# A change to a kernel

A Trainium2 kernel in Tile for eight cores. Each change is traced through the code before it is run; then its result is given, and at the end why.

## The inputs

From the reference program:

~~~python
D_MODEL = 1024
BATCH = 1
SEQ = 512
DEPTH = 2
CHUNK = 64
N_EVEN = (DEPTH + 1) // 2
N_ODD = DEPTH // 2
D_MIX = D_MODEL
D_A = D_MIX // 2
A_HEADS = 8
A_HEAD_DIM = D_A // A_HEADS
A_CONV = 4
LRU_C = 8.0
D_B = D_MIX // 2
B_GROUPS = 8
B_GROUP_DIM = D_B // B_GROUPS
SGU_BLOCK = 128
N_HEADS = 16
HEAD_DIM = D_MODEL // N_HEADS
N_PREV_CHUNKS = 8
BAND = (N_PREV_CHUNKS + 1) * CHUNK
MAX_REL = 256
N_REL = 2 * MAX_REL + 1
D_FF = 2752
FFN_CONV = 3
EPS = 1e-6
NEG_INF = -1e30
kernel_name = "hybrid_rglru_sgu_bandattn_convffn"
~~~

The reference program's inputs, by name, type and shape, before any split over the cores:

~~~text
x: bfloat16 [1, 512, 1024]
norm_ab: bfloat16 [1, 1024]
w_in_ab: bfloat16 [1, 1024, 2048]
lru_conv_w: bfloat16 [1, 4, 512]
lru_conv_b: bfloat16 [1, 512]
lru_gate_r_w: bfloat16 [1, 8, 64, 64]
lru_gate_r_b: bfloat16 [1, 512]
lru_gate_i_w: bfloat16 [1, 8, 64, 64]
lru_gate_i_b: bfloat16 [1, 512]
lru_lambda: bfloat16 [1, 512]
sgu_ln_g: bfloat16 [1, 512]
sgu_ln_b: bfloat16 [1, 512]
sgu_w: bfloat16 [1, 8, 128, 128]
sgu_b: bfloat16 [1, 8, 128]
w_out_ab: bfloat16 [1, 1024, 1024]
norm_attn: bfloat16 [1, 1024]
w_qkv: bfloat16 [1, 1024, 3072]
rel_bias: bfloat16 [1, 16, 513]
w_o: bfloat16 [1, 1024, 1024]
norm_ffn: bfloat16 [2, 1024]
ffn_w_up: bfloat16 [2, 1024, 5504]
ffn_conv_w: bfloat16 [2, 3, 5504]
ffn_conv_b: bfloat16 [2, 5504]
ffn_w_down: bfloat16 [2, 2752, 1024]
norm_final: bfloat16 [1024]
~~~

## The kernel

This version passes the check below. Parts that the changes do not touch are left out, as marked.

~~~python
from concourse import mybir
import concourse.bass as bass
from concourse.masks import make_identity
ALL8 = ("core_a", "core_b", "hbm")
GROUPS = [list(range(8))]
PIECES = [(0, 256), (256, 512)]
T = 512
KT = 8
FF = 344
FFT = [128, 128, 88]
PAD = 4
LRU_C = 8.0
EPS = 1e-6
BF = mybir.dt.bfloat16
F16 = mybir.dt.float16
F32 = mybir.dt.float32
F32R = mybir.dt.float32r
I32 = mybir.dt.int32
AF = mybir.ActivationFunctionType
ALU = mybir.AluOpType
AX = mybir.AxisListType
def input_shard_spec():
# ... lines 23 to 42 left out
class K:
    def __init__(self, tc, ins, outs):
        self.tc = tc
        self.nc = tc.nc
        self.ins = {k: v[:] for k, v in ins.items()}
        self.out = outs[0]
    def rstd(self, out, ms):
        self.nc.gpsimd.tensor_tensor(out, ms, self.powc[:, 0:1].broadcast_to(list(ms.shape)), ALU.pow)
    def row_bcast(self, rb, j, rstd):
        nc = self.nc
        s, e = PIECES[j]
        n = e - s
        nt = n // 128
        dg = self.work.tile([128, nt, 128], F32R, tag="dg", name="dg")
        psb = self.ps.tile([128, n], F32, tag="misc", bufs=3, name="psb")
        for t in range(nt):
            nc.vector.tensor_scalar(dg[:, t, :], self.ident[:], rstd[:, t : t + 1], None, ALU.mult)
            nc.tensor.matmul(
                psb[:, t * 128 : (t + 1) * 128], lhsT=self.ones_r[:], rhs=dg[:, t, :], start=True, stop=True
            )
        nc.scalar.copy(rb[:, PAD + s : PAD + e], psb[:])
    def load(self):
        nc, ins = self.nc, self.ins
        W = self.wpool
        dma = nc.sync.dma_start
        x = ins["x"][0]
        self.xin = W.tile([128, 4, 1024], BF, name="xin")
        self.w_in = W.tile([128, KT, 256], BF, name="w_in")
        self.w_in16 = W.tile([128, KT, 256], F16, name="w_in16")
        self.w_out = W.tile([128, KT, 128], BF, name="w_out")
        self.w_o = W.tile([128, KT, 128], BF, name="w_o")
        self.w_qkv = W.tile([128, KT, 3, 128], BF, name="w_qkv")
        self.w_up = [W.tile([128, KT, 2, FF], BF, name=f"w_up{l}") for l in range(2)]
        self.w_dn = [W.tile([128, 3, KT, 128], BF, name=f"w_dn{l}") for l in range(2)]
        self.xs = W.tile([128, 4, 128], BF, name="xs")
        self.prA = W.tile([16, 128], BF, name="prA")
        self.prB = W.tile([52, 128], BF, name="prB")
        self.gates = W.tile([65, 2, 64], BF, name="gates")
        self.sguw = W.tile([128, 128], BF, name="sguw")
        self.bsrow = W.tile([1, 128], BF, name="bsrow")
        self.lnb_b = W.tile([128, 64], BF, name="lnb_b")
        self.relraw = W.tile([2, 513], BF, name="relraw")
        self.reltab = W.tile([2, 640], BF, name="reltab")
        self.relr = W.tile([128, 2, 512], BF, name="relr")
        self.relw = W.tile([128, 2, 512], BF, name="relw")
        prA, prB = self.prA, self.prB
        for t in range(4):
            nc.scalar.dma_start(out=self.xin[:, t, :], in_=x[t * 128 : (t + 1) * 128, :])
        nc.vector.memset(prA[:], 0.0)
        nc.vector.memset(prB[:], 0.0)
        pid = nc.sync.partition_id()
        wi = ins["w_in_ab"][0]
        for g, src in enumerate((0, 2, 1, 3)):
            dma(
                out=self.w_in[:, :, g * 64 : (g + 1) * 64],
                in_=wi[:, bass.ds(pid * 64 + 512 * src, 64)].rearrange("(t p) c -> p t c", p=128),
            )
        g = nc.gpsimd.dma_start
        g(out=prA[0:8, :], in_=ins["norm_ab"][0].rearrange("(k p) -> k p", p=128))
        g(out=prA[8:12, 0:64], in_=ins["lru_conv_w"][0])
        g(out=prA[12:13, 0:64], in_=ins["lru_conv_b"])
        g(out=prA[13:14, 0:64], in_=ins["lru_lambda"])
        g(out=prA[14:15, 64:128], in_=ins["sgu_ln_g"])
        g(out=self.gates[0:64, 0, :], in_=ins["lru_gate_r_w"][0, 0])
        g(out=self.gates[0:64, 1, :], in_=ins["lru_gate_i_w"][0, 0])
        g(out=self.gates[64:65, 0, :], in_=ins["lru_gate_r_b"])
        g(out=self.gates[64:65, 1, :], in_=ins["lru_gate_i_b"])
        g(out=self.sguw[:], in_=ins["sgu_w"][0, 0])
        g(out=self.bsrow[:], in_=ins["sgu_b"][0])
        g(out=self.lnb_b[:], in_=ins["sgu_ln_b"].broadcast_to([128, 64]))
        dma(
            out=self.xs[:],
            in_=x[:, bass.ds(pid * 128, 128)].rearrange("(t p) c -> p t c", p=128),
        )
        dma(out=prB[48:49, :], in_=ins["norm_attn"])
        dma(out=prB[49:51, :], in_=ins["norm_ffn"])
        dma(out=prB[51:52, :], in_=ins["norm_final"].unsqueeze(0))
        wo = ins["w_out_ab"][0]
        dma(out=self.w_out[0:64, :, :], in_=wo[0:512, :].rearrange("(r p) c -> p r c", p=64))
        dma(out=self.w_out[64:128, :, :], in_=wo[512:1024, :].rearrange("(r p) c -> p r c", p=64))
        cw = ins["ffn_conv_w"].rearrange("l k (g c) -> (l k g) c", g=2)
        cb = ins["ffn_conv_b"].rearrange("l (g c) -> (l g) c", g=2)
        for t in range(3):
            off = pid * FF + t * 128
            dma(out=prB[t * 12 : t * 12 + 12, 0 : FFT[t]], in_=cw[:, bass.ds(off, FFT[t])])
            dma(out=prB[36 + t * 4 : 40 + t * 4, 0 : FFT[t]], in_=cb[:, bass.ds(off, FFT[t])])
        def ffn_up(l):
            for t in range(2):
                o = 2752 * t
                dma(
                    out=self.w_up[l][:, :, t, :],
                    in_=ins["ffn_w_up"][l, :, bass.ds(pid * FF + o, FF)].rearrange("(t p) c -> p t c", p=128),
                )
        def ffn_dn(l):
            wd = ins["ffn_w_down"][l].rearrange("(r q) c -> q r c", q=FF)
            for t in range(3):
                dma(
                    out=self.w_dn[l][0 : FFT[t], t, :, :],
                    in_=wd[t * 128 : t * 128 + FFT[t], :, :],
                )
        ffn_up(0)
        dma(out=self.relraw[:], in_=ins["rel_bias"][0])
# ... lines 145 to 154 left out
        scr = nc.dram_tensor("rel_scratch", [2, 640], BF)
        dma(out=scr[:, 0:639], in_=self.reltab[:, 0:639])
        for h in range(2):
            dma(out=self.relr[:, h, :], in_=bass.AP(scr, h * 640, [[1, 128], [1, 512]]))
        dma(out=self.w_o[:], in_=ins["w_o"][0].rearrange("(r p) c -> p r c", p=128))
        ffn_up(1)
        ffn_dn(1)
    def prep(self):
        nc = self.nc
        W = self.wpool
        self.ident = W.tile([128, 128], BF, name="ident")
        make_identity(nc, self.ident[:])
        self.ident16 = W.tile([128, 128], F16, name="ident16")
        nc.gpsimd.tensor_copy(self.ident16[:], self.ident[:])
        self.powc = W.tile([128, 2], F32, name="powc")
        nc.gpsimd.memset(self.powc[:, 0:1], -0.5)
        nc.gpsimd.memset(self.powc[:, 1:2], 0.5)
        self.ones = W.tile([128, 128], BF, name="ones")
        nc.gpsimd.memset(self.ones[:], 1.0)
        self.mean1 = W.tile([128, 1], BF, name="mean1")
        nc.gpsimd.memset(self.mean1[:], 1.0 / 1024)
        self.ones_r = W.tile([128, 128], F32R, name="ones_r")
        nc.gpsimd.memset(self.ones_r[:].bitcast(F32), 1.0)
        self.xT = W.tile([128, KT, PAD + T], BF, name="xT")
        nc.gpsimd.memset(self.xT[:, :, 0:PAD], 0.0)
        self.rb = [W.tile([128, PAD + T], F32, name=f"rb{i}") for i in range(2)]
        for b in self.rb:
            nc.gpsimd.memset(b[:, 0:PAD], 0.0)
        self.ac = W.tile([65, T], F16, name="ac")
        nc.gpsimd.memset(self.ac[64:65, :], 1.0)
        for st in range(2):
            nc.gpsimd.memset(self.x_recv[st][0][:, :, 0:1], 0.0)
    def prep2(self):
        nc = self.nc
        W = self.wpool
        pst = self.ps.tile([128, 16], BF, tag="misc", bufs=3, name="pst")
        nc.tensor.transpose(pst[:], self.prA[:], self.ident[0:16, 0:16])
        self.pa = W.tile([128, 16], F32, name="pa")
        nc.vector.tensor_copy(self.pa[:], pst[:])
        pa = self.pa
        for k in range(KT):
            nc.vector.tensor_scalar(self.w_in16[:, k, :], self.w_in[:, k, :], pa[:, k : k + 1], None, ALU.mult)
        nc.scalar.preload_act_table_set("natural_log_exp_and_others")
        sp = W.tile([64, 8], F32, name="sp")
        lam = pa[0:64, 13:14]
        nc.vector.tensor_scalar(sp[:, 0:1], lam, -1.0, None, ALU.mult)
        nc.vector.tensor_tensor(sp[:, 3:4], lam, sp[:, 0:1], ALU.min)
        nc.vector.tensor_scalar(sp[:, 4:5], sp[:, 0:1], 0.0, None, ALU.max)
        nc.scalar.activation(sp[:, 1:2], sp[:, 3:4], AF.Exp)
        nc.scalar.activation(sp[:, 2:3], sp[:, 1:2], AF.Ln, bias=1.0)
        nc.vector.tensor_tensor(sp[:, 6:7], sp[:, 4:5], sp[:, 2:3], ALU.add)
        nc.vector.tensor_scalar(sp[:, 5:6], sp[:, 6:7], 0.5 * LRU_C * 0.5, None, ALU.mult)
        nc.scalar.preload_act_table_set("gelu_apprx_tanh_and_others")
        self.sp = sp
        psw = self.ps.tile([128, 128], BF, tag="misc", bufs=3, name="psw")
        nc.tensor.transpose(psw[:], self.sguw[:], self.ident[:])
        self.swT = W.tile([128, 128], BF, name="swT")
        nc.vector.tensor_copy(self.swT[:], psw[:])
        nc.vector.memset(self.swT[64:128, 0:64], 0.0)
        psc = self.ps.tile([128, 128], F32, tag="misc", bufs=3, name="psc")
        nc.tensor.matmul(psc[64:128, :], lhsT=self.lnb_b[:], rhs=self.swT[:], start=True, stop=False)
        nc.tensor.matmul(
            psc[64:128, :], lhsT=self.ones[0:1, 0:64], rhs=self.bsrow[:], start=False, stop=True
        )
        self.sguC = W.tile([128, 128], F32, name="sguC")
        nc.vector.tensor_copy(self.sguC[64:128, :], psc[64:128, :])
    def prep_res(self):
        nc = self.nc
        self.xres = self.wpool.tile([128, T], F32, name="xres")
        psx = self.ps.tile([128, T], BF, tag="misc", bufs=3, name="psx")
        for t in range(4):
            nc.tensor.transpose(psx[:, t * 128 : (t + 1) * 128], self.xs[:, t, :], self.ident[:])
        nc.vector.tensor_copy(self.xres[:], psx[:])
        pst = self.ps.tile([128, 52], BF, tag="misc", bufs=3, name="pstb")
        nc.tensor.transpose(pst[:], self.prB[:], self.ident[0:52, 0:52])
        self.pc = self.wpool.tile([128, 52], F32, name="pc")
        nc.vector.tensor_copy(self.pc[:], pst[:])
        nc.vector.tensor_scalar(self.pc[:, 1:48:2], self.pc[:, 1:48:2], 0.5, None, ALU.mult)
    def prep_bias(self):
        nc = self.nc
        flip = self.wpool.tile([128, 128], BF, name="flip")
# ... lines 236 to 240 left out
        for h in range(2):
            psf = self.ps.tile([128, 512], F32, tag="misc", bufs=3, name="psf")
            nc.tensor.matmul(psf[:], lhsT=flip[:], rhs=self.relr[:, h, :], start=True, stop=True)
            nc.vector.tensor_copy(self.relw[:, h, :], psf[:])
        nc.vector.memset(self.relw[0:64, :, 448:512], -1e30)
    def first_norm(self, j):
        nc = self.nc
        s, e = PIECES[j]
        t0, t1 = s // 128, e // 128
        nt = t1 - t0
        n = e - s
        ss = self.small.tile([128, nt], F32, tag="fn_ss", name="ss")
        rstd = self.small.tile([128, nt], F32, tag="fn_r", name="rstd")
        for t in range(t0, t1):
            junk = self.work.tile([128, 1024], BF, tag="junk", bufs=1, name="junk")
            nc.scalar.activation(
                junk[:], self.xin[:, t, :], AF.Square, scale=1.0 / 32, accum_out=ss[:, t - t0 : t - t0 + 1]
            )
        nc.vector.tensor_scalar(ss[:], ss[:], EPS, None, ALU.add)
        self.rstd(rstd[:], ss[:])
        self.row_bcast(self.rb[1], j, rstd)
        kpb = 1024 // n
        for k0 in range(0, KT, kpb):
            pst = self.ps.tile([128, kpb, n], BF, tag="misc", bufs=3, name="pstx")
            for k in range(kpb):
                for t in range(nt):
                    nc.tensor.transpose(
                        pst[:, k, t * 128 : (t + 1) * 128],
                        self.xin[:, t0 + t, (k0 + k) * 128 : (k0 + k + 1) * 128],
                        self.ident[:],
                    )
            dst = self.xT[:, k0 : k0 + kpb, PAD + s : PAD + e]
            if (k0 // kpb) % 2 == 0:
                nc.scalar.copy(dst, pst[:])
            else:
                nc.vector.tensor_copy(dst, pst[:])
        return rstd
    def mixer_in(self, j, rstd):
        nc = self.nc
        s, e = PIECES[j]
        n = e - s
        nt = n // 128
        xT, rb = self.xT, self.rb[1]
        st = {}
        psv = self.ps.tile([128, nt, 64], F32, tag="acc", bufs=2, name="psv")
        for t in range(nt):
            for k in range(KT):
                nc.tensor.matmul(
                    psv[:, t, :],
                    lhsT=xT[:, k, PAD + s + t * 128 : PAD + s + (t + 1) * 128],
                    rhs=self.w_in16[:, k, 192:256],
                    start=k == 0,
                    stop=k == KT - 1,
                )
        psz = self.ps.tile([128, n + 3], F32, tag="up", bufs=3, name="psz")
        for k in range(KT):
            nc.tensor.matmul(
                psz[:], lhsT=self.w_in16[:, k, 0:128], rhs=xT[:, k, PAD + s - 3 : PAD + e],
                start=k == 0, stop=k == KT - 1,
            )
        psg = self.ps.tile([128, n], F32, tag="up", bufs=3, name="psg")
        for k in range(KT):
            nc.tensor.matmul(
                psg[0:64, :], lhsT=self.w_in16[:, k, 128:192], rhs=xT[:, k, PAD + s : PAD + e],
                start=k == 0, stop=k == KT - 1,
            )
        W = self.work
        gv = W.tile([128, nt, 64], F32, tag="gv", name="gv")
        for t in range(nt):
            nc.scalar.activation(gv[:, t, :], psv[:, t, :], AF.Gelu_apprx_tanh, scale=rstd[:, t : t + 1])
        lnst = self.keep.tile([128, nt, 6], F32, name=f"lnst{j}")
        for t in range(nt):
            nc.vector.bn_stats(lnst[:, t, :], gv[:, t, :])
        cc = self.cc
        recv = self.ln_recv[j]
        sem = self.sem()
        cc.remote_dma_broadcast_einops(
            recv[:], lnst[:].rearrange("p t f -> p (t f)"), remote_sem=sem, repeat="R p f -> S p R f"
        )
        cc.wait_inc(sem, 16, acquire=[recv[:]])
        pa = self.pa
        z = W.tile([128, n + 3], F32, tag="mz", name="mz")
        nc.vector.tensor_tensor(z[:], psz[:], rb[:, PAD + s - 3 : PAD + e], ALU.mult)
        zg = W.tile([64, n], F32, tag="mzg", name="mzg")
        nc.vector.tensor_tensor(zg[:], psg[0:64, :], rb[0:64, PAD + s : PAD + e], ALU.mult)
        c = W.tile([64, n], F32, tag="cva", bufs=1, name="cva")
        nc.scalar.activation(c[:], z[0:64, 3 : 3 + n], AF.Identity, bias=pa[0:64, 12:13], scale=pa[0:64, 11:12])
        c2 = W.tile([64, n], F32, tag="cvb", bufs=1, name="cvb")
        nc.vector.scalar_tensor_tensor(c2[:], z[0:64, 2 : 2 + n], pa[0:64, 10:11], c[:], ALU.mult, ALU.add)
        c3 = W.tile([64, n], F32, tag="cvc", bufs=1, name="cvc")
        nc.vector.scalar_tensor_tensor(c3[:], z[0:64, 1 : 1 + n], pa[0:64, 9:10], c2[:], ALU.mult, ALU.add)
        ac = self.ac
        nc.vector.scalar_tensor_tensor(ac[0:64, s:e], z[0:64, 0:n], pa[0:64, 8:9], c3[:], ALU.mult, ALU.add)
        psr = self.ps.tile([64, 2, n], F32, tag="misc", bufs=3, name="psr")
        for g in range(2):
            nc.tensor.matmul(psr[:, g, :], lhsT=self.gates[:, g, :], rhs=ac[:, s:e], start=True, stop=True)
        ga = W.tile([64, n], F32, tag="ga", name="ga")
        gu = W.tile([128, n], F32, tag="gu", name="gu")
        nc.scalar.activation(ga[:], zg[:], AF.Gelu_apprx_tanh)
        nc.scalar.activation(gu[64:128, :], z[64:128, 3 : 3 + n], AF.Gelu_apprx_tanh)
        th = W.tile([64, 2, n], F32, tag="th", name="th")
        nc.scalar.activation(th[:], psr[:], AF.Tanh, scale=0.5)
        tt = W.tile([64, n], F32, tag="tt", name="tt")
        nc.scalar.activation(tt[:], th[:, 0, :], AF.Tanh, bias=self.sp[:, 5:6], scale=self.sp[:, 5:6])
        st.update(ga=ga, gu=gu, th=th, tt=tt, gv=gv, recv=recv)
        self.mx[j] = st
    def mixer_sgu(self, j):
        nc = self.nc
        s, e = PIECES[j]
        n = e - s
        nt = n // 128
        W = self.work
        st = self.mx[j]
        mv = self.small.tile([128, nt, 2], F32, tag="mv", name="mv")
        rv = st["recv"][:].rearrange("p r (t f) -> p r t f", f=6)
        for t in range(nt):
            nc.vector.bn_aggr(mv[:, t, :], rv[:, :, t, :])
        rstd = self.small.tile([128, nt], F32, tag="lnr", name="lnr")
        nc.vector.tensor_scalar(rstd[:], mv[:, :, 1], EPS, None, ALU.add)
        self.rstd(rstd[:], rstd[:])
        vn = W.tile([128, nt, 64], F16, tag="vn", name="vn")
        for t in range(nt):
            nc.vector.tensor_scalar(
                vn[:, t, :], st["gv"][:, t, :], mv[:, t, 0:1], rstd[:, t : t + 1], ALU.subtract, ALU.mult
            )
        psm = self.ps.tile([128, n], F32, tag="misc", bufs=3, name="psm")
        for t in range(nt):
            nc.tensor.matmul(
                psm[64:128, t * 128 : (t + 1) * 128], lhsT=vn[:, t, :], rhs=self.swT[:], start=True, stop=True
            )
        y = self.ypay[j]
        m = W.tile([128, n], F32, tag="sgm", name="sgm")
        nc.vector.scalar_tensor_tensor(
            m[64:128, :].rearrange("p (t i) -> p t i", i=128),
            psm[64:128, :].rearrange("p (t i) -> p t i", i=128),
            self.pa[64:128, 14:15],
            self.sguC[64:128, :].unsqueeze(1).broadcast_to([64, nt, 128]),
            ALU.mult,
            ALU.add,
        )
        nc.vector.tensor_tensor(y[64:128, :], m[64:128, :], st["gu"][64:128, :], ALU.mult)
    def mixer_lru(self, j):
        nc = self.nc
        s, e = PIECES[j]
        n = e - s
        W = self.work
        st = self.mx[j]
        th, tt = st["th"], st["tt"]
        sq = W.tile([64, n], F32, tag="lsq", bufs=1, name="lsq")
        nc.vector.tensor_scalar(tt[:], tt[:], 0.0, None, ALU.max)
        nc.gpsimd.tensor_tensor(sq[:], tt[:], self.powc[0:64, 1:2].broadcast_to([64, n]), ALU.pow)
        den = W.tile([64, n], F32, tag="lden", bufs=1, name="lden")
        nc.vector.tensor_scalar(den[:], tt[:], 1.0, None, ALU.add)
        rc = W.tile([64, n], F32, tag="lrc", bufs=1, name="lrc")
        nc.vector.reciprocal(rc[:], den[:])
        a = W.tile([64, n], F32, tag="la", name="la")
        nc.vector.tensor_scalar(a[:], rc[:], 2.0, -1.0, ALU.mult, ALU.add)
        ix = W.tile([64, n], F32, tag="lix", bufs=1, name="lix")
        nc.vector.scalar_tensor_tensor(ix[:], th[:, 1, :], 1.0, self.ac[0:64, s:e], ALU.add, ALU.mult)
        ir = W.tile([64, n], F32, tag="lir", bufs=1, name="lir")
        nc.vector.tensor_tensor(ir[:], ix[:], rc[:], ALU.mult)
        u = W.tile([64, n], F32, tag="lu", bufs=1, name="lu")
        nc.vector.tensor_tensor(u[:], ir[:], sq[:], ALU.mult)
        h = self.hs
        init = 0.0 if s == 0 else h[:, s - 1 : s]
        nc.vector.tensor_tensor_scan(h[:, s:e], a[:], u[:], init, ALU.mult, ALU.add)
        y = self.ypay[j]
        nc.vector.tensor_tensor(y[0:64, :], h[:, s:e], st["ga"][:], ALU.mult)
        self.bcast(self.y_recv[j][:], y)
    def sem(self):
        self.nsem += 1
        return self.cc.sems[self.nsem - 1]
    def bcast(self, recv, src):
        sem = self.sem()
        self.cc.remote_dma_broadcast_einops(
            recv, src[:], remote_sem=sem, repeat="R p f -> S p R f"
        )
        self.cc.wait_inc(sem, 16, acquire=[recv])
    def proj_out(self, j, recv, w, stage, gcol):
        nc = self.nc
        s, e = PIECES[j]
        n = e - s
        ps = self.ps.tile([128, n], F32, tag="acc", bufs=2, name="pso")
        for r in range(8):
            nc.tensor.matmul(ps[:], lhsT=w[:, r, :], rhs=recv[:, r, :], start=r == 0, stop=r == 7)
        self.resid(j, ps, stage, gcol)
    def resid(self, j, ps, stage, gcol):
# ... lines 428 to 430 left out
        nt = n // 128
# ... lines 432 to 434 left out
        sq = self.work.tile([128, n], BF, tag="sq", name="sq")
        nc.scalar.activation(sq[:], xr, AF.Square)
        pay = self.xpay[stage][j]
        pss = self.ps.tile([128, nt], F32, tag="misc", bufs=3, name="pss")
# ... lines 439 to 445 left out
        else:
            xg = self.work.tile([128, n], BF, tag="xgf", name="xgf")
            nc.vector.tensor_scalar(xg[:], xr, g, None, ALU.mult)
            pst = self.ps.tile([128, n], BF, tag="misc", bufs=3, name="pstf")
# ... lines 450 to 456 left out
    def norm_stats(self, j, stage):
# ... lines 458 to 460 left out
        nt = n // 128
        recv = self.x_recv[stage][j]
        ss = self.small.tile([128, nt], F32, tag="nss", name="nss")
# ... lines 464 to 466 left out
        rstd = self.small.tile([128, nt], F32, tag="nrs", name="nrs")
        self.rstd(rstd[:], ss[:])
        return rstd
    def norm_in(self, j, stage):
        nc = self.nc
        s, e = PIECES[j]
        recv = self.x_recv[stage][j]
        if j > 0 and stage != 1:
            m = (PIECES[j - 1][1] - PIECES[j - 1][0]) // 2
            nc.vector.tensor_copy(recv[:, :, 0:1], self.x_recv[stage][j - 1][:, :, m : m + 1])
        rstd = self.norm_stats(j, stage)
        self.row_bcast(self.rb[stage % 2], j, rstd)
        return rstd
    def ffn_up(self, j, l, stage):
# ... lines 481 to 483 left out
        rb = self.rb[stage % 2]
        recv = self.x_recv[stage][j]
        W = self.work
        for t in range(3):
            m = FFT[t]
            res = []
            for g in range(2):
                ps = self.ps.tile([128, n + 2], F32, tag="up", bufs=3, name="psup")
                for k in range(KT):
                    nc.tensor.matmul(
                        ps[0:m, :],
                        lhsT=self.w_up[l][:, k, g, t * 128 : t * 128 + m],
                        rhs=recv[:, k, 0 : 1 + n // 2].bitcast(BF),
                        start=k == 0,
                        stop=k == KT - 1,
                    )
                def col(i):
                    c = t * 12 + (3 * l + i) * 2 + g if i < 3 else 36 + t * 4 + 2 * l + g
                    return self.pc[0:m, c : c + 1]
                z = W.tile([128, n + 2], F32, tag="fz", name="fz")
                nc.vector.tensor_tensor(z[0:m, :], ps[0:m, :], rb[0:m, PAD + s - 2 : PAD + e], ALU.mult)
                a = W.tile([128, n], F32, tag="fa", name="fa")
                nc.scalar.activation(
                    a[0:m, :], z[0:m, 2 : 2 + n], AF.Identity, bias=col(3), scale=col(2)
                )
                b = W.tile([128, n], F32, tag="fb", name="fb")
                nc.vector.scalar_tensor_tensor(
                    b[0:m, :], z[0:m, 1 : 1 + n], col(1), a[0:m, :], ALU.mult, ALU.add
                )
                c = W.tile([128, n], F32 if g == 0 else F16, tag=f"fc{g}", name="fc")
                nc.vector.scalar_tensor_tensor(
                    c[0:m, :], z[0:m, 0:n], col(0), b[0:m, :], ALU.mult, ALU.add
                )
                res.append(c)
            gt, ut = res
            th = W.tile([128, n], F32, tag="fth", name="fth")
            nc.scalar.activation(th[0:m, :], gt[0:m, :], AF.Tanh, scale=0.5)
            sg = W.tile([128, n], F16, tag="fsg", name="fsg")
            nc.vector.scalar_tensor_tensor(sg[0:m, :], th[0:m, :], 1.0, gt[0:m, :], ALU.add, ALU.mult)
            h = self.hpay[l][j][t]
            nc.vector.tensor_tensor(h[:], sg[0:m, :], ut[0:m, :], ALU.mult)
            self.bcast(self.h_recv[l][j][t][:], h)
    def ffn_down(self, j, l, stage, gcol):
# ... lines 527 to 529 left out
        ps = self.ps.tile([128, n], F32, tag="acc", bufs=2, name="psd")
# ... lines 531 to 539 left out
    def qkv(self, j, stage, rstd):
# ... lines 541 to 543 left out
        rb = self.rb[stage % 2][:, PAD + s : PAD + e]
        xg = self.x_recv[stage][j]
        for i, dst in enumerate((self.qT, self.kT)):
            ps = self.ps.tile([128, n], F32, tag="acc", bufs=2, name="psqk")
# ... lines 548 to 556 left out
        for t in range(s // 128, e // 128):
            ps = self.ps.tile([128, 128], F32, tag="acc", bufs=2, name="psv2")
# ... lines 559 to 565 left out
    def attn(self, j):
        nc = self.nc
        s, e = PIECES[j]
        W = self.work
        o = self.opay[j]
        for qt in range(s // 128, e // 128):
            w = (qt + 1) * 128
            pso = self.ps.tile([128, 128], F32, tag="acc", bufs=2, name="psov")
            for h in range(2):
                hp = slice(h * 64, (h + 1) * 64)
                pss = self.ps.tile([128, w], F32, tag="up", bufs=3, name="pssc")
# ... lines 577 to 580 left out
                sb = W.tile([128, 512], F32, tag="asb", name="asb")
                mx = self.small.tile([128, 4], F32, tag="amx", name="amx")
# ... lines 583 to 587 left out
                p = W.tile([128, 512], F16, tag="ap", name="ap")
# ... lines 589 to 591 left out
                pst = self.ps.tile([128, 512], F16, tag="misc", bufs=3, name="pstp")
# ... lines 593 to 596 left out
                pt = W.tile([128, 512], F16, tag="apt", name="apt")
# ... lines 598 to 608 left out
    def final(self, j):
# ... lines 610 to 612 left out
        nt = n // 128
        recv = self.x_recv[3][j]
        rstd = self.norm_stats(j, 3)
        for t in range(nt):
            fo = self.work.tile([128, 8, 128], BF, tag="asb", name="fo")
# ... lines 618 to 623 left out
    def build(self):
        tc, nc = self.tc, self.nc
        NP = len(PIECES)
        self.nsem = 0
        self.mx = [None] * NP
# ... lines 629 to 634 left out
        ):
            kp = self.keep
            ln = [e - s for s, e in PIECES]
            self.ln_recv = [kp.tile([128, 8, ln[j] // 128 * 6], F32, name=f"lnr{j}") for j in range(NP)]
            self.ypay = [kp.tile([128, ln[j]], F16, name=f"yp{j}") for j in range(NP)]
            self.y_recv = [kp.tile([128, 8, ln[j]], F16, name=f"yr{j}") for j in range(NP)]
            xw = [n // 2 + n // 128 for n in ln]
            self.xpay = [[kp.tile([128, xw[j]], F32, name=f"xp{st}_{j}") for j in range(NP)] for st in range(4)]
            xr = [[kp.tile([128, 8, 1 + xw[j]], F32, name=f"xr{st}_{j}") for j in range(NP)] for st in range(2)]
            self.x_recv = [xr[0], xr[1], xr[0], xr[1]]
            self.hpay = [[[kp.tile([FFT[t], ln[j]], F16, name=f"hp{l}_{j}_{t}") for t in range(3)] for j in range(NP)] for l in range(2)]
            hr = [[kp.tile([FFT[t], 8, ln[j]], F16, name=f"hr{j}_{t}") for t in range(3)] for j in range(NP)]
            self.h_recv = [hr, hr]
            self.opay = [kp.tile([128, ln[j]], F16, name=f"op{j}") for j in range(NP)]
            self.o_recv = self.y_recv
            self.qT = kp.tile([128, T], F16, name="qT")
            self.kT = kp.tile([128, T], F16, name="kT")
            self.vt = kp.tile([128, 4, 128], F16, name="vt")
            self.hs = kp.tile([64, T], F32, name="hs")
            shared = [*self.ln_recv, *self.y_recv]
            shared = [t[:] for t in shared]
            for st in range(2):
                shared += [t[:, :, 1:] for t in self.x_recv[st]]
            for j in range(NP):
                shared += [t[:] for t in hr[j]]
            nsem = (1 + 1 + 4 + 6 + 1) * NP
            with tc.collective(replica_groups=GROUPS, shared_outs=shared, sems=nsem) as self.cc:
                P = range(NP)
                self.prep()
                self.load()
                self.prep2()
                for j in P:
                    rstd = self.first_norm(j)
                    self.mixer_in(j, rstd)
                    self.mixer_sgu(j)
                    self.mixer_lru(j)
                self.prep_res()
                for j in P:
                    self.proj_out(j, self.y_recv[j], self.w_out, 0, 49)
                for j in P:
                    self.norm_in(j, 0)
# ... lines 676 to 690 left out
                for j in P:
                    self.final(j)
def kernel(tc, ins, outs):
    K(tc, ins, outs).build()
~~~

## The check

Each version is built for the chip and then run in the instruction-level simulator with its race detector on. The run must end, and the outputs must be finite and agree with the reference within bounds. A version can fail by a data race, a semaphore race, a deadlock, NaN or inf, wrong values, a read of memory that it has not written, or a refusal by the build. The simulator fills memory that was never written with NaN and refuses most reads of bytes that still belong to an earlier tile. Tile gives a tile its slot at its first write; tiles of one tag take their slots in the order in which the code first writes them, while other ready work may be reordered; a deadlock over slots is found when the kernel is built.

## Change 1, to the kernel above

~~~diff
--- before.py
+++ after.py
@@ -75,7 +75,8 @@
         self.w_up = [W.tile([128, KT, 2, FF], BF, name=f"w_up{l}") for l in range(2)]
         self.w_dn = [W.tile([128, 3, KT, 128], BF, name=f"w_dn{l}") for l in range(2)]
         self.xs = W.tile([128, 4, 128], BF, name="xs")
-        self.prA = W.tile([16, 128], BF, name="prA")
+        self.prA = W.tile([8, 128], BF, name="prA")
+        self.prN = W.tile([8, 128], BF, name="prN")
         self.prB = W.tile([52, 128], BF, name="prB")
         self.gates = W.tile([65, 2, 64], BF, name="gates")
         self.sguw = W.tile([128, 128], BF, name="sguw")
@@ -86,10 +87,12 @@
         self.relr = W.tile([128, 2, 512], BF, name="relr")
         self.relw = W.tile([128, 2, 512], BF, name="relw")
         prA, prB = self.prA, self.prB
-        for t in range(4):
-            nc.scalar.dma_start(out=self.xin[:, t, :], in_=x[t * 128 : (t + 1) * 128, :])
+        adma = nc.scalar.dma_start
         nc.vector.memset(prA[:], 0.0)
         nc.vector.memset(prB[:], 0.0)
+        for t in range(4):
+            adma(out=self.xin[:, t, :], in_=x[t * 128 : (t + 1) * 128, :])
+        dma(out=self.prN[:], in_=ins["norm_ab"][0].rearrange("(k p) -> k p", p=128))
         pid = nc.sync.partition_id()
         wi = ins["w_in_ab"][0]
         for g, src in enumerate((0, 2, 1, 3)):
@@ -97,12 +100,11 @@
                 out=self.w_in[:, :, g * 64 : (g + 1) * 64],
                 in_=wi[:, bass.ds(pid * 64 + 512 * src, 64)].rearrange("(t p) c -> p t c", p=128),
             )
+        adma(out=prA[0:4, 0:64], in_=ins["lru_conv_w"][0])
+        adma(out=prA[4:5, 0:64], in_=ins["lru_conv_b"])
+        adma(out=prA[5:6, 0:64], in_=ins["lru_lambda"])
+        adma(out=prA[6:7, 64:128], in_=ins["sgu_ln_g"])
         g = nc.gpsimd.dma_start
-        g(out=prA[0:8, :], in_=ins["norm_ab"][0].rearrange("(k p) -> k p", p=128))
-        g(out=prA[8:12, 0:64], in_=ins["lru_conv_w"][0])
-        g(out=prA[12:13, 0:64], in_=ins["lru_conv_b"])
-        g(out=prA[13:14, 0:64], in_=ins["lru_lambda"])
-        g(out=prA[14:15, 64:128], in_=ins["sgu_ln_g"])
         g(out=self.gates[0:64, 0, :], in_=ins["lru_gate_r_w"][0, 0])
         g(out=self.gates[0:64, 1, :], in_=ins["lru_gate_i_w"][0, 0])
         g(out=self.gates[64:65, 0, :], in_=ins["lru_gate_r_b"])
@@ -166,9 +168,10 @@
         make_identity(nc, self.ident[:])
         self.ident16 = W.tile([128, 128], F16, name="ident16")
         nc.gpsimd.tensor_copy(self.ident16[:], self.ident[:])
-        self.powc = W.tile([128, 2], F32, name="powc")
+        self.powc = W.tile([128, 1], F32, name="powc")
         nc.gpsimd.memset(self.powc[:, 0:1], -0.5)
-        nc.gpsimd.memset(self.powc[:, 1:2], 0.5)
+        self.tiny = W.tile([64, 1], F32, name="tiny")
+        nc.gpsimd.memset(self.tiny[:], 1e-30)
         self.ones = W.tile([128, 128], BF, name="ones")
         nc.gpsimd.memset(self.ones[:], 1.0)
         self.mean1 = W.tile([128, 1], BF, name="mean1")
@@ -187,24 +190,34 @@
     def prep2(self):
         nc = self.nc
         W = self.wpool
-        pst = self.ps.tile([128, 16], BF, tag="misc", bufs=3, name="pst")
-        nc.tensor.transpose(pst[:], self.prA[:], self.ident[0:16, 0:16])
-        self.pa = W.tile([128, 16], F32, name="pa")
+        pst = self.ps.tile([128, 8], BF, tag="misc", bufs=3, name="pstn")
+        nc.tensor.transpose(pst[:], self.prN[:], self.ident[0:8, 0:8])
+        self.pn = W.tile([128, 8], F32, name="pn")
+        nc.vector.tensor_copy(self.pn[:], pst[:])
+        for k in range(KT):
+            nc.vector.tensor_scalar(
+                self.w_in16[:, k, :], self.w_in[:, k, :], self.pn[:, k : k + 1], None, ALU.mult
+            )
+    def prep3(self):
+        nc = self.nc
+        W = self.wpool
+        pst = self.ps.tile([128, 8], BF, tag="misc", bufs=3, name="pst")
+        nc.tensor.transpose(pst[:], self.prA[:], self.ident[0:8, 0:8])
+        self.pa = W.tile([128, 8], F32, name="pa")
         nc.vector.tensor_copy(self.pa[:], pst[:])
         pa = self.pa
-        for k in range(KT):
-            nc.vector.tensor_scalar(self.w_in16[:, k, :], self.w_in[:, k, :], pa[:, k : k + 1], None, ALU.mult)
-        nc.scalar.preload_act_table_set("natural_log_exp_and_others")
         sp = W.tile([64, 8], F32, name="sp")
-        lam = pa[0:64, 13:14]
+        lam = pa[0:64, 5:6]
         nc.vector.tensor_scalar(sp[:, 0:1], lam, -1.0, None, ALU.mult)
         nc.vector.tensor_tensor(sp[:, 3:4], lam, sp[:, 0:1], ALU.min)
         nc.vector.tensor_scalar(sp[:, 4:5], sp[:, 0:1], 0.0, None, ALU.max)
+        nc.scalar.preload_act_table_set("natural_log_exp_and_others")
         nc.scalar.activation(sp[:, 1:2], sp[:, 3:4], AF.Exp)
         nc.scalar.activation(sp[:, 2:3], sp[:, 1:2], AF.Ln, bias=1.0)
+        nc.scalar.preload_act_table_set("gelu_apprx_tanh_and_others")
         nc.vector.tensor_tensor(sp[:, 6:7], sp[:, 4:5], sp[:, 2:3], ALU.add)
-        nc.vector.tensor_scalar(sp[:, 5:6], sp[:, 6:7], 0.5 * LRU_C * 0.5, None, ALU.mult)
-        nc.scalar.preload_act_table_set("gelu_apprx_tanh_and_others")
+        nc.vector.tensor_scalar(sp[:, 5:6], sp[:, 6:7], 0.25 * LRU_C, None, ALU.mult)
+        nc.vector.tensor_scalar(sp[:, 7:8], sp[:, 6:7], -0.5 * LRU_C, None, ALU.mult)
         self.sp = sp
         psw = self.ps.tile([128, 128], BF, tag="misc", bufs=3, name="psw")
         nc.tensor.transpose(psw[:], self.sguw[:], self.ident[:])
@@ -243,22 +256,30 @@
             nc.tensor.matmul(psf[:], lhsT=flip[:], rhs=self.relr[:, h, :], start=True, stop=True)
             nc.vector.tensor_copy(self.relw[:, h, :], psf[:])
         nc.vector.memset(self.relw[0:64, :, 448:512], -1e30)
-    def first_norm(self, j):
+    def first_stats(self, j):
         nc = self.nc
         s, e = PIECES[j]
         t0, t1 = s // 128, e // 128
         nt = t1 - t0
-        n = e - s
         ss = self.small.tile([128, nt], F32, tag="fn_ss", name="ss")
         rstd = self.small.tile([128, nt], F32, tag="fn_r", name="rstd")
         for t in range(t0, t1):
-            junk = self.work.tile([128, 1024], BF, tag="junk", bufs=1, name="junk")
-            nc.scalar.activation(
-                junk[:], self.xin[:, t, :], AF.Square, scale=1.0 / 32, accum_out=ss[:, t - t0 : t - t0 + 1]
-            )
+            acc = ss[:, t - t0 : t - t0 + 1]
+            junk = self.work.tile([128, 1024], BF, tag=f"junk{t % 2}", bufs=1, name="junk")
+            if t % 2 == 0:
+                nc.scalar.activation(junk[:], self.xin[:, t, :], AF.Square, scale=1.0 / 32, accum_out=acc)
+            else:
+                nc.vector.tensor_tensor_reduce(
+                    junk[:], self.xin[:, t, :], self.xin[:, t, :], 1.0 / 1024, 0.0, ALU.mult, ALU.add, acc
+                )
         nc.vector.tensor_scalar(ss[:], ss[:], EPS, None, ALU.add)
         self.rstd(rstd[:], ss[:])
-        self.row_bcast(self.rb[1], j, rstd)
+        return rstd
+    def first_T(self, j):
+        nc = self.nc
+        s, e = PIECES[j]
+        n = e - s
+        t0, nt = s // 128, n // 128
         kpb = 1024 // n
         for k0 in range(0, KT, kpb):
             pst = self.ps.tile([128, kpb, n], BF, tag="misc", bufs=3, name="pstx")
@@ -274,13 +295,12 @@
                 nc.scalar.copy(dst, pst[:])
             else:
                 nc.vector.tensor_copy(dst, pst[:])
-        return rstd
-    def mixer_in(self, j, rstd):
+    def mixer_mm(self, j):
         nc = self.nc
         s, e = PIECES[j]
         n = e - s
         nt = n // 128
-        xT, rb = self.xT, self.rb[1]
+        xT = self.xT
         st = {}
         psv = self.ps.tile([128, nt, 64], F32, tag="acc", bufs=2, name="psv")
         for t in range(nt):
@@ -304,46 +324,82 @@
                 psg[0:64, :], lhsT=self.w_in16[:, k, 128:192], rhs=xT[:, k, PAD + s : PAD + e],
                 start=k == 0, stop=k == KT - 1,
             )
+        self.mx[j] = dict(psv=psv, psz=psz, psg=psg)
+    def mixer_v(self, j, rstd):
+        nc = self.nc
+        s, e = PIECES[j]
+        n = e - s
+        nt = n // 128
+        st = self.mx[j]
         W = self.work
         gv = W.tile([128, nt, 64], F32, tag="gv", name="gv")
         for t in range(nt):
-            nc.scalar.activation(gv[:, t, :], psv[:, t, :], AF.Gelu_apprx_tanh, scale=rstd[:, t : t + 1])
+            nc.scalar.activation(gv[:, t, :], st["psv"][:, t, :], AF.Gelu_apprx_tanh, scale=rstd[:, t : t + 1])
         lnst = self.keep.tile([128, nt, 6], F32, name=f"lnst{j}")
         for t in range(nt):
             nc.vector.bn_stats(lnst[:, t, :], gv[:, t, :])
-        cc = self.cc
-        recv = self.ln_recv[j]
-        sem = self.sem()
-        cc.remote_dma_broadcast_einops(
-            recv[:], lnst[:].rearrange("p t f -> p (t f)"), remote_sem=sem, repeat="R p f -> S p R f"
-        )
-        cc.wait_inc(sem, 16, acquire=[recv[:]])
-        pa = self.pa
+        self.bcast(self.ln_recv[j][:], lnst[:].rearrange("p t f -> p (t f)"))
+        st["gv"] = gv
+    def mixer_conv(self, j):
+        nc = self.nc
+        s, e = PIECES[j]
+        n = e - s
+        st = self.mx[j]
+        W = self.work
+        rb, pa = self.rb[1], self.pa
         z = W.tile([128, n + 3], F32, tag="mz", name="mz")
-        nc.vector.tensor_tensor(z[:], psz[:], rb[:, PAD + s - 3 : PAD + e], ALU.mult)
+        nc.vector.tensor_tensor(z[:], st["psz"][:], rb[:, PAD + s - 3 : PAD + e], ALU.mult)
+        c = W.tile([64, n], F32, tag="cva", bufs=1, name="cva")
+        nc.scalar.activation(c[:], z[0:64, 3 : 3 + n], AF.Identity, bias=pa[0:64, 4:5], scale=pa[0:64, 3:4])
         zg = W.tile([64, n], F32, tag="mzg", name="mzg")
-        nc.vector.tensor_tensor(zg[:], psg[0:64, :], rb[0:64, PAD + s : PAD + e], ALU.mult)
-        c = W.tile([64, n], F32, tag="cva", bufs=1, name="cva")
-        nc.scalar.activation(c[:], z[0:64, 3 : 3 + n], AF.Identity, bias=pa[0:64, 12:13], scale=pa[0:64, 11:12])
+        nc.vector.tensor_tensor(zg[:], st["psg"][0:64, :], rb[0:64, PAD + s : PAD + e], ALU.mult)
         c2 = W.tile([64, n], F32, tag="cvb", bufs=1, name="cvb")
-        nc.vector.scalar_tensor_tensor(c2[:], z[0:64, 2 : 2 + n], pa[0:64, 10:11], c[:], ALU.mult, ALU.add)
+        nc.vector.scalar_tensor_tensor(c2[:], z[0:64, 2 : 2 + n], pa[0:64, 2:3], c[:], ALU.mult, ALU.add)
         c3 = W.tile([64, n], F32, tag="cvc", bufs=1, name="cvc")
-        nc.vector.scalar_tensor_tensor(c3[:], z[0:64, 1 : 1 + n], pa[0:64, 9:10], c2[:], ALU.mult, ALU.add)
+        nc.vector.scalar_tensor_tensor(c3[:], z[0:64, 1 : 1 + n], pa[0:64, 1:2], c2[:], ALU.mult, ALU.add)
         ac = self.ac
-        nc.vector.scalar_tensor_tensor(ac[0:64, s:e], z[0:64, 0:n], pa[0:64, 8:9], c3[:], ALU.mult, ALU.add)
-        psr = self.ps.tile([64, 2, n], F32, tag="misc", bufs=3, name="psr")
-        for g in range(2):
-            nc.tensor.matmul(psr[:, g, :], lhsT=self.gates[:, g, :], rhs=ac[:, s:e], start=True, stop=True)
+        nc.vector.scalar_tensor_tensor(ac[0:64, s:e], z[0:64, 0:n], pa[0:64, 0:1], c3[:], ALU.mult, ALU.add)
         ga = W.tile([64, n], F32, tag="ga", name="ga")
         gu = W.tile([128, n], F32, tag="gu", name="gu")
         nc.scalar.activation(ga[:], zg[:], AF.Gelu_apprx_tanh)
         nc.scalar.activation(gu[64:128, :], z[64:128, 3 : 3 + n], AF.Gelu_apprx_tanh)
-        th = W.tile([64, 2, n], F32, tag="th", name="th")
+        st.update(ga=ga, gu=gu)
+    def mixer_gates(self, j):
+        nc = self.nc
+        s, e = PIECES[j]
+        n = e - s
+        st = self.mx[j]
+        W = self.work
+        sp = self.sp
+        psr = self.ps.tile([64, 2, n], F32, tag="misc", bufs=3, name="psr")
+        for g in range(2):
+            nc.tensor.matmul(psr[:, g, :], lhsT=self.gates[:, g, :], rhs=self.ac[:, s:e], start=True, stop=True)
+        th = W.tile([64, 2, n], F32, tag="th", bufs=1, name="th")
         nc.scalar.activation(th[:], psr[:], AF.Tanh, scale=0.5)
-        tt = W.tile([64, n], F32, tag="tt", name="tt")
-        nc.scalar.activation(tt[:], th[:, 0, :], AF.Tanh, bias=self.sp[:, 5:6], scale=self.sp[:, 5:6])
-        st.update(ga=ga, gu=gu, th=th, tt=tt, gv=gv, recv=recv)
-        self.mx[j] = st
+        tt = W.tile([64, n], F32, tag="tt", bufs=1, name="tt")
+        nc.scalar.activation(tt[:], th[:, 0, :], AF.Tanh, bias=sp[:, 5:6], scale=sp[:, 5:6])
+        nc.scalar.preload_act_table_set("natural_log_exp_and_others")
+        a = W.tile([64, n], F32, tag="la", bufs=1, name="la")
+        nc.scalar.activation(a[:], th[:, 0, :], AF.Exp, bias=sp[:, 7:8], scale=sp[:, 7:8])
+        lg = W.tile([64, n], F32, tag="llg", bufs=1, name="llg")
+        nc.scalar.activation(lg[:], tt[:], AF.Ln, bias=self.tiny[:], scale=0.25)
+        sq = W.tile([64, n], F32, tag="lsq", bufs=1, name="lsq")
+        nc.scalar.activation(sq[:], lg[:], AF.Exp, scale=0.5)
+        if j < len(PIECES) - 1:
+            nc.scalar.preload_act_table_set("gelu_apprx_tanh_and_others")
+        else:
+            nc.scalar.preload_act_table_set("exp_and_others")
+        ix = W.tile([64, n], F32, tag="lix", bufs=1, name="lix")
+        nc.vector.scalar_tensor_tensor(ix[:], th[:, 1, :], 1.0, self.ac[0:64, s:e], ALU.add, ALU.mult)
+        ia = W.tile([64, n], F32, tag="lia", bufs=1, name="lia")
+        nc.vector.scalar_tensor_tensor(ia[:], a[:], 1.0, ix[:], ALU.add, ALU.mult)
+        u = W.tile([64, n], F32, tag="lu", bufs=1, name="lu")
+        nc.vector.tensor_tensor(u[:], ia[:], sq[:], ALU.mult)
+        h = self.hs
+        init = 0.0 if s == 0 else h[:, s - 1 : s]
+        nc.vector.tensor_tensor_scan(h[:, s:e], a[:], u[:], init, ALU.mult, ALU.add)
+        y = self.ypay[j]
+        nc.vector.tensor_tensor(y[0:64, :], h[:, s:e], st["ga"][:], ALU.mult)
     def mixer_sgu(self, j):
         nc = self.nc
         s, e = PIECES[j]
@@ -352,7 +408,7 @@
         W = self.work
         st = self.mx[j]
         mv = self.small.tile([128, nt, 2], F32, tag="mv", name="mv")
-        rv = st["recv"][:].rearrange("p r (t f) -> p r t f", f=6)
+        rv = self.ln_recv[j][:].rearrange("p r (t f) -> p r t f", f=6)
         for t in range(nt):
             nc.vector.bn_aggr(mv[:, t, :], rv[:, :, t, :])
         rstd = self.small.tile([128, nt], F32, tag="lnr", name="lnr")
@@ -373,39 +429,12 @@
         nc.vector.scalar_tensor_tensor(
             m[64:128, :].rearrange("p (t i) -> p t i", i=128),
             psm[64:128, :].rearrange("p (t i) -> p t i", i=128),
-            self.pa[64:128, 14:15],
+            self.pa[64:128, 6:7],
             self.sguC[64:128, :].unsqueeze(1).broadcast_to([64, nt, 128]),
             ALU.mult,
             ALU.add,
         )
         nc.vector.tensor_tensor(y[64:128, :], m[64:128, :], st["gu"][64:128, :], ALU.mult)
-    def mixer_lru(self, j):
-        nc = self.nc
-        s, e = PIECES[j]
-        n = e - s
-        W = self.work
-        st = self.mx[j]
-        th, tt = st["th"], st["tt"]
-        sq = W.tile([64, n], F32, tag="lsq", bufs=1, name="lsq")
-        nc.vector.tensor_scalar(tt[:], tt[:], 0.0, None, ALU.max)
-        nc.gpsimd.tensor_tensor(sq[:], tt[:], self.powc[0:64, 1:2].broadcast_to([64, n]), ALU.pow)
-        den = W.tile([64, n], F32, tag="lden", bufs=1, name="lden")
-        nc.vector.tensor_scalar(den[:], tt[:], 1.0, None, ALU.add)
-        rc = W.tile([64, n], F32, tag="lrc", bufs=1, name="lrc")
-        nc.vector.reciprocal(rc[:], den[:])
-        a = W.tile([64, n], F32, tag="la", name="la")
-        nc.vector.tensor_scalar(a[:], rc[:], 2.0, -1.0, ALU.mult, ALU.add)
-        ix = W.tile([64, n], F32, tag="lix", bufs=1, name="lix")
-        nc.vector.scalar_tensor_tensor(ix[:], th[:, 1, :], 1.0, self.ac[0:64, s:e], ALU.add, ALU.mult)
-        ir = W.tile([64, n], F32, tag="lir", bufs=1, name="lir")
-        nc.vector.tensor_tensor(ir[:], ix[:], rc[:], ALU.mult)
-        u = W.tile([64, n], F32, tag="lu", bufs=1, name="lu")
-        nc.vector.tensor_tensor(u[:], ir[:], sq[:], ALU.mult)
-        h = self.hs
-        init = 0.0 if s == 0 else h[:, s - 1 : s]
-        nc.vector.tensor_tensor_scan(h[:, s:e], a[:], u[:], init, ALU.mult, ALU.add)
-        y = self.ypay[j]
-        nc.vector.tensor_tensor(y[0:64, :], h[:, s:e], st["ga"][:], ALU.mult)
         self.bcast(self.y_recv[j][:], y)
     def sem(self):
         self.nsem += 1
@@ -500,20 +529,20 @@
                 def col(i):
                     c = t * 12 + (3 * l + i) * 2 + g if i < 3 else 36 + t * 4 + 2 * l + g
                     return self.pc[0:m, c : c + 1]
-                z = W.tile([128, n + 2], F32, tag="fz", name="fz")
+                z = W.tile([128, n + 2], F16, tag="fz", name="fz")
                 nc.vector.tensor_tensor(z[0:m, :], ps[0:m, :], rb[0:m, PAD + s - 2 : PAD + e], ALU.mult)
-                a = W.tile([128, n], F32, tag="fa", name="fa")
+                a = W.tile([128, n], F16, tag="fa", name="fa")
                 nc.scalar.activation(
                     a[0:m, :], z[0:m, 2 : 2 + n], AF.Identity, bias=col(3), scale=col(2)
                 )
-                b = W.tile([128, n], F32, tag="fb", name="fb")
+                b = W.tile([128, n], F16, tag="fb", name="fb")
+                nc.scalar.activation(b[0:m, :], z[0:m, 1 : 1 + n], AF.Copy, scale=col(1))
+                c0 = W.tile([128, n], F16, tag="fc0", name="fc0")
                 nc.vector.scalar_tensor_tensor(
-                    b[0:m, :], z[0:m, 1 : 1 + n], col(1), a[0:m, :], ALU.mult, ALU.add
-                )
-                c = W.tile([128, n], F32 if g == 0 else F16, tag=f"fc{g}", name="fc")
-                nc.vector.scalar_tensor_tensor(
-                    c[0:m, :], z[0:m, 0:n], col(0), b[0:m, :], ALU.mult, ALU.add
-                )
+                    c0[0:m, :], z[0:m, 0:n], col(0), a[0:m, :], ALU.mult, ALU.add
+                )
+                c = W.tile([128, n], F16, tag=f"fd{g}", name="fd")
+                nc.vector.tensor_tensor(c[0:m, :], c0[0:m, :], b[0:m, :], ALU.add)
                 res.append(c)
             gt, ut = res
             th = W.tile([128, n], F32, tag="fth", name="fth")
@@ -662,12 +691,25 @@
                 P = range(NP)
                 self.prep()
                 self.load()
-                self.prep2()
-                for j in P:
-                    rstd = self.first_norm(j)
-                    self.mixer_in(j, rstd)
-                    self.mixer_sgu(j)
-                    self.mixer_lru(j)
+                with tc.manual_schedule(engines={mybir.EngineType.Activation}):
+                    self.prep2()
+                    r0 = self.first_stats(0)
+                    self.first_T(0)
+                    self.prep3()
+                    r1 = self.first_stats(1)
+                    self.first_T(1)
+                    self.row_bcast(self.rb[1], 0, r0)
+                    self.mixer_mm(0)
+                    self.row_bcast(self.rb[1], 1, r1)
+                    self.mixer_v(0, r0)
+                    self.mixer_conv(0)
+                    self.mixer_mm(1)
+                    self.mixer_v(1, r1)
+                    self.mixer_gates(0)
+                    self.mixer_sgu(0)
+                    self.mixer_conv(1)
+                    self.mixer_gates(1)
+                    self.mixer_sgu(1)
                 self.prep_res()
                 for j in P:
                     self.proj_out(j, self.y_recv[j], self.w_out, 0, 49)
~~~

### Trace

1. Hunks in order.
 - `load` tiles: `prA` becomes [8,128]; new `prN` [8,128].
 - `load` DMAs: the `prA` memset precedes the scalar-queue DMAs. `norm_ab` goes to `prN` on sync, and `prA` rows 0:4, 4:5, 5:6, 6:7 are filled on the scalar queue.
 - `prep`: `powc` becomes [128,1]; new `tiny` [64,1] = 1e-30.
 - `prep2`/`prep3`: `pn` scales `w_in16`; `pa` has 8 columns; `sp` columns 5 and 7 are both used.
 - `first_stats`/`first_T`: split of `first_norm`; tags `junk0`, `junk1`; a vector `tensor_tensor_reduce`.
 - `mixer_mm`, `mixer_v`, `mixer_conv`, `mixer_gates`: split of `mixer_in` and `mixer_lru`; `th`, `tt`, `la` get bufs=1; new tags `llg`, `lia`.
 - `mixer_sgu`: `pa` column 6, and it now issues the y broadcast.
 - `ffn_up`: F16 temporaries, tags `fc0`, `fd0`, `fd1`, a Copy activation.
 - `build`: Activation in a manual schedule, pieces 0 and 1 interleaved.

2. Who writes `prA` and `prN` before they are read? `prN` is filled whole by one DMA of 8 rows by 128. `prA` is zeroed by `nc.vector.memset(prA[:], 0.0)`, then conv weights land in rows 0-3, the bias in row 4, lambda in row 5, and the SGU gain in row 6, columns 64:128. Row 7 and the unused halves stay zero. After the transpose, `pa[0:64, 0:4]` are taps, `pa[0:64, 4:5]` the bias, `pa[0:64, 5:6]` lambda and `pa[64:128, 6:7]` the gain. Each read uses that number: taps 3, 2, 1, 0 with offsets 3, 2, 1, 0; `lam = pa[0:64, 5:6]`; `self.pa[64:128, 6:7]`. The renumbering is complete in the printed lines.

3. The transposes: input [8,128], identity `self.ident[0:8, 0:8]`, output [128,8] BF in PSUM. The Trainium skill says a 2-byte PE transpose writes pairs into aligned words; 8 elements at unit step is an even run, so every element lands in place.

4. Does the removed `powc[:, 1:2]` have a reader left? The only printed reader was `mixer_lru`, which is deleted. `rstd` reads column 0. The omitted lines of `final` and `attn` cannot be checked.

5. Is the new recurrence arithmetic the same? Let p = `sp[:,6:7]`, r = th+1. Old: t = tanh(2pr), a = 2/(1+t) - 1 = exp(-4pr). New: column 7 is -0.5*8*p = -4p, and `a` = Exp(-4p*th - 4p), which is equal. Old u = ix*sqrt(t)/(1+t). New `sq` = exp(0.5*ln(0.25t + 1e-30)) = 0.5*sqrt(t), and (a+1) = 2/(1+t), so `u` = ix*(2/(1+t))*0.5*sqrt(t). Identical.

6. Can Ln take a negative argument now that `ALU.max` with 0 is gone? p = max(-lam,0) + ln(1+exp(min(lam,-lam))) is nonnegative. `th` is a tanh, at least -1, and bias and scale are the same column, so the fused p5*th + p5 is nonnegative unless tanh overshoots -1. Even t = 0 gives ln(1e-30), about -69, and a finite exp. Only an approximation overshoot at saturated gates could give NaN; a small residual doubt.

7. Is `tensor_tensor_reduce` correct? Both inputs are `self.xin[:, t, :]`, scale 1/1024, initial 0, mult then add, into F32 `acc`. This matches Square with scale 1/32. For t=0 ACT writes column 0; for t=1 vector writes column 1; t=2 and t=3 repeat that. `ss[:]` is fully written before EPS is added. `junk0`/`junk1` each hold one slot, reused at t=2/t=3 after their own engine's earlier write. Both SBUF inputs start at partition 0, so the skill's quadrant hang rule is not met. The Trainium skill does not say how the builder orders the arguments.

8. PSUM slots. `up` has 3: psz0 takes 0, psg0 takes 1, psz1 takes 2, and psg1 needs slot 0. psz0 is last read by `z` in `mixer_conv(0)`, which is written before `mixer_mm(1)`, and that read needs only `rb[1]` for piece 0 (psb0). No cycle. `acc` has 2: psv0 and psv1. `misc` has 3 and each tile is emptied in the same function; psr in `mixer_gates` is read by `th`, psm by `m`. Banks stay 3+2+3 = 8.

9. Could ACT's fixed order deadlock? Its sequence is squares for piece 0, copies of `first_T(0)`, Exp/Ln of `prep3`, square for piece 1, copies, psb0 copy, psb1 copy, gelu gv0, `c`/`ga`/`gu` of piece 0, gelu gv1, gates 0, conv 1, gates 1. psb1's copy needs r1, from pieces already earlier in ACT order. gates 0 needs `ac`, made by vector from `c` earlier on ACT. conv 1 needs psz1 and rb only. Nothing waits on a later ACT instruction through data.

10. Through slots? r0 stays live until `mixer_v(0)` while r1 is written, so tag `fn_r` needs two slots; with one, psb1's copy would wait on r1, which waits on gv0 behind that copy. The `small` pool depth is in the omitted lines of `build`, so this is not decidable there. `gv` likewise has gv0 read in `mixer_sgu(0)` after gv1 is written; in `work`, the explicit `bufs=1` on other tags points to a larger default. `gu0` is read in `mixer_sgu(0)` before `mixer_conv(1)`. `th`, `tt`, `la` with one slot: gates(0) finishes reading them in its own body before gates(1) writes.

11. `rb[1]` overlap: conv(0) reads columns 1 to 260 exclusive (PAD-3 to PAD+256); row_bcast(1) writes 260 to 516. Disjoint. conv(1) reads 257 to 516, both written. `xT` for j=1 reads PAD+253 on, written by `first_T(0)` and `first_T(1)`.

12. Broadcasts. `mixer_v` calls `self.bcast` with an AP, and `src[:]` on an AP is ordinary indexing. Semaphores are now ln0, ln1, y0, y1: four distinct `self.nsem` values, same total and same order on all cores. Is `ypay` whole when sent? `y[0:64]` is written in `mixer_gates(j)`, `y[64:128]` in `mixer_sgu(j)`, then `self.bcast(self.y_recv[j][:], y)`. The scan for piece 1 reads `h[:, 255:256]`, written by gates(0).

13. `ffn_up`: z*col(2)+col(3) in `a`, z*col(1) in `b`, z*col(0)+a in `c0`, then the sum: the same three taps. These are SBUF F16 outputs, and normalised activations are far from F16's limit; rounding near 5e-4 is modest beside BF weights. The Copy with a [m,1] scale is the affine scale the skill describes for ACTIVATE. `fc0` is consumed by the next add; `fd0` and `fd1` are separate tags. Space: `fz`, `fa`, `fb` halve, and `lden`, `lrc`, `lir` vanish, against one extra 2 KiB junk and the 512- or 1024-byte tags `llg`, `lia`, `fd0` and `fd1`, so the `work` pool does not grow.

14. Table sets: `natural_log_exp_and_others` is named by the skill as holding exp and ln, which covers `a`, `lg` and `sq`; Tanh runs before the switch, under the gelu set that the earlier code also used.

15. Weighing: no certain fault follows from the printed lines. The riskiest new access is r1 written while r0 is live, which rests on the unseen `small` depth; next is the unclamped Ln, where step 6 leaves a small residual doubt. The forecast is a pass.

Verdict before the run: it passes the check (chance of passing: 77 in 100).

### Result

The version passed the check.

## Why change 1 passed

A near version read memory that it had not written, or went out of bounds:

~~~text
concourse.bass_interp.WorkerFailure: Worker process crashed during simulation: 1 (exit code 1), 2 (exit code 1), 3 (exit code 1), 4 (exit code 1), 5 (exit code 1), 7 (exit code 1), 8 (exit code 1)
Worker 1 raised RuntimeError: Attempt to read data for sbuf tensor yp0_111 (id: 8) accessed memory that's partially uninitialized
(The other workers' errors are in this exception's `raised`, and on stderr.)
~~~

From that version to this one:

~~~diff
--- before.py
+++ after.py
@@ -401,5 +401,4 @@
         y = self.ypay[j]
         nc.vector.tensor_tensor(y[0:64, :], h[:, s:e], st["ga"][:], ALU.mult)
-        self.bcast(self.y_recv[j][:], y)
     def mixer_sgu(self, j):
         nc = self.nc
@@ -437,4 +436,5 @@
         )
         nc.vector.tensor_tensor(y[64:128, :], m[64:128, :], st["gu"][64:128, :], ALU.mult)
+        self.bcast(self.y_recv[j][:], y)
     def sem(self):
         self.nsem += 1
~~~

The easiest place to break was the y payload. Two functions fill its halves: `mixer_gates` writes `y[0:64, :]` and `mixer_sgu` writes `y[64:128, :]`, and `build` now calls `self.mixer_gates(0)` before `self.mixer_sgu(0)`. The send must therefore follow the second half. It does: `self.bcast(self.y_recv[j][:], y)` stands after `nc.vector.tensor_tensor(y[64:128, :], ...)` in `mixer_sgu`.

The near version differs only in keeping that call in `mixer_gates`, where rows 64 to 127 have no writer yet. Its message names `yp0_111` as "partially uninitialized", which is `self.ypay[0]`. The message names no instruction; the only printed read of `ypay` is the broadcast's `src[:]`, and the diff moves that call alone.

The deciding rule comes from the code and the message: dependencies follow written order, so a send written before a write is not held for it. `cc.wait_inc` in `bcast` could not help, since it only declares a count that later uses of `recv` wait for and does not guard the source. In the kernel before the change, `mixer_sgu` ran before `mixer_lru`, which protected the send at the end of `mixer_lru`.

On a chip. No chip run of this version is shown, and a pass in the simulator leaves that open.

The trace in hindsight. Step 12 decided it: it asked whether `ypay` is whole when sent and closed that with the moved `bcast`. The last step ranks other accesses as riskier.

False steps. Step 9 says "squares for piece 0, copies of `first_T(0)`". ACT has one square there (t=0; t=1 goes to vector) and one copy (1024 // 256 puts four of the eight blocks in a group, so there are two groups, the second on vector). It also says that conv 1 needs "psz1 and rb only", but `mixer_conv` reads psg1 and `pa` as well. The order it argues is unaffected.

Step 10 rested on left-out lines, the `small` depth, and on a guess about `work`. The pass settles that no slot deadlock arises. It also answers the argument-order doubt of step 7, the left-out `powc` readers of step 4, and, for these inputs, the Ln overshoot of step 6.

To carry over. When a split or reorder lets two functions each fill half of a payload, check that the send is written after the later of the two writes in the new call order.
